# A change to a kernel

A Trainium2 kernel in Tile for eight cores. Each change is traced through the code before it is run; then its result is given, and at the end why.

## The inputs

From the reference program:

~~~python
D_MODEL = 1024
BATCH = 1
SEQ = 1024
DEPTH = 1
N_META = 16
GRID_W = 64
EPS = 1e-6
MLA_HEADS = 8
MLA_NOPE = 128
MLA_ROPE = 64
MLA_V = 128
MLA_Q_RANK = 256
MLA_KV_RANK = 256
MLA_WIDTH = MLA_HEADS * MLA_V
ROPE_BASE = 10000.0
Q_BLOCK = 128
NA_HEADS = 16
NA_HEAD_DIM = 64
NA_WIDTH = NA_HEADS * NA_HEAD_DIM
NA_WIN_R = 8
NA_WIN_C = 16
D_INNER = MLA_WIDTH + NA_WIDTH
IN_SIZES = (MLA_Q_RANK, MLA_KV_RANK, MLA_ROPE, MLA_WIDTH, NA_WIDTH, NA_WIDTH, NA_WIDTH, NA_WIDTH)
D_IN_PROJ = sum(IN_SIZES)
kernel_name = "hybrid_mla_neighbourhood_attention_encoder_layer"
_drawn_inputs = setup_float32
def setup_float32(seed: int = 0) -> dict:
    key = jax.random.key(0)
    ks = jax.random.split(key, 20)
    f32 = jnp.float32
    def nrm(k, shape, scale):
        return jax.random.normal(k, shape, f32) * scale
    def gain(k, shape):
        return 1.0 + 0.05 * jax.random.normal(k, shape, f32)
    return {
        "x": jax.random.normal(ks[0], (BATCH, SEQ, D_MODEL), f32),
        "meta_tokens": nrm(ks[1], (N_META, D_MODEL), 1.0),
        "norm_w": gain(ks[2], (DEPTH, D_MODEL)),
        "w_in": nrm(ks[3], (DEPTH, D_MODEL, D_IN_PROJ), D_MODEL ** -0.5),
        "q_lat_norm_w": gain(ks[4], (DEPTH, MLA_Q_RANK)),
        "kv_lat_norm_w": gain(ks[5], (DEPTH, MLA_KV_RANK)),
        "w_uq": nrm(ks[6], (DEPTH, MLA_Q_RANK, MLA_HEADS * (MLA_NOPE + MLA_ROPE)), MLA_Q_RANK ** -0.5),
        "w_ukv": nrm(ks[7], (DEPTH, MLA_KV_RANK, MLA_HEADS * (MLA_NOPE + MLA_V)), MLA_KV_RANK ** -0.5),
        "mla_qn_w": gain(ks[8], (DEPTH, MLA_NOPE)),
        "mla_qpe_w": gain(ks[9], (DEPTH, MLA_ROPE)),
        "mla_kn_w": gain(ks[10], (DEPTH, MLA_NOPE)),
        "mla_kpe_w": gain(ks[11], (DEPTH, MLA_ROPE)),
        "na_q_norm_w": gain(ks[12], (DEPTH, NA_HEAD_DIM)),
        "na_k_norm_w": gain(ks[13], (DEPTH, NA_HEAD_DIM)),
        "na_rel_bias": nrm(ks[14], (DEPTH, NA_HEADS, 2 * NA_WIN_R - 1, 2 * NA_WIN_C - 1), 0.5),
        "na_meta_bias": nrm(ks[15], (DEPTH, NA_HEADS, N_META), 0.5),
        "w_out": nrm(ks[16], (DEPTH, D_INNER, D_MODEL), D_INNER ** -0.5),
    }
def setup_float32(seed=0):
    import zlib
    import numpy as np
    out = dict(_drawn_inputs(seed))
    spreads = {}
    factors = {'norm_w': 7.907,
     'q_lat_norm_w': 8.0,
     'kv_lat_norm_w': 8.0,
     'mla_qn_w': 8.0,
     'mla_qpe_w': 8.0,
     'mla_kn_w': 8.0,
     'mla_kpe_w': 8.0,
     'na_q_norm_w': 8.0,
     'na_k_norm_w': 8.0,
     'na_meta_bias': 5.907}
    for name, (base, spread) in spreads.items():
        noise = np.random.default_rng([zlib.crc32(name.encode()), seed]).standard_normal(out[name].shape)
        drawn = base * np.exp(spread * noise) if base else spread * noise
        out[name] = jnp.asarray(drawn.astype(out[name].dtype))
    for name, factor in factors.items():
        out[name] = (out[name] * factor).astype(out[name].dtype)
    return out
def setup_inputs():
    return {k: jnp.asarray(v).astype(jnp.bfloat16) for k, v in setup_float32(0).items()}
~~~

## The kernel

This version passes the check below. Lines that stand in the diff are not repeated here, as marked.

~~~python
import numpy as np
import ml_dtypes
import concourse.bass as bass
from concourse import mybir
from concourse import replica_groups as RG
from contextlib import ExitStack
ALU = mybir.AluOpType
AF = mybir.ActivationFunctionType
AX = mybir.AxisListType
BF = mybir.dt.bfloat16
FH = mybir.dt.float16
F32 = mybir.dt.float32
EPS = 1e-6
ALL = [list(range(8))]
def input_shard_spec():
    C = ("core_a", "core_b", "hbm")
    return {
        "x": (None, C, None),
        "w_uq": (None, None, C),
        "w_ukv": (None, None, C),
        "na_rel_bias": (None, C, None, None),
        "na_meta_bias": (None, C, None),
    }
def _tables():
    pos = np.arange(1040, dtype=np.float64)
    inv = 10000.0 ** (-(np.arange(0, 64, 2, dtype=np.float64) / 64))
    ang = pos[:, None] * inv[None]
    cos, sin = np.cos(ang), np.sin(ang)
    rope = np.concatenate([cos, cos, -sin, sin], 1).astype(np.float32)
    ident = np.eye(128)
    anti = np.zeros((64, 192))
    for d in range(31):
        anti[d, 78 - d] = 1
        anti[32 + d, 142 - d] = 1
    c = np.arange(64)
    c0 = np.clip(c - 8, 0, 48)
    ok = (c[None, :] >= c0[:, None]) & (c[None, :] < c0[:, None] + 16)
    m = np.where(ok, 0.0, -30000.0)
    mask = np.concatenate([m, m], 0)
# ... lines 40 to 47 stand in the diff
    out = outs[0]
    rope_np, const_np = _tables()
    rope_d = nc.inline_tensor(rope_np, name="rope_tab")
    const_d = nc.inline_tensor(const_np, name="const_tab")
    sdma, gdma, adma = nc.sync.dma_start, nc.gpsimd.dma_start, nc.scalar.dma_start
    pid_s = nc.sync.partition_id()
    def bcast(src, n):
        return bass.AP(tensor=src.tensor, offset=src.offset, ap=[[0, 128], [1, n]])
    def row(src):
        return src.rearrange("(a b) -> a b", a=1)
    with ExitStack() as st:
        cp = st.enter_context(tc.sbuf_pool(name="const", bufs=1))
        wk = st.enter_context(tc.sbuf_pool(name="work", bufs=3))
        sp_ = st.enter_context(tc.psum_pool(name="s", bufs=4))
        tpp = st.enter_context(tc.psum_pool(name="tp", bufs=2))
        op_ = st.enter_context(tc.psum_pool(name="op", bufs=2))
        def T(shape, dt, name):
            return cp.tile(shape, dt, name=name)
        def S(shape=(128, 512)):
            return sp_.tile(list(shape), F32, name="s")
        def O(shape):
            return op_.tile(list(shape), F32, name="o")
        def TP(dt):
            return tpp.tile([128, 8, 128], dt, name="tp")
# ... lines 72 to 188 stand in the diff
            nc.vector.tensor_scalar(wq2[:, 1:2], vec[:, 6:7], vec[:, 7:8], 8.0, ALU.mult, ALU.mult)
# ... lines 190 to 268 stand in the diff
            nc.gpsimd.tensor_copy(XI[:, hh, 0:576], Xf[:, hh, 3 * 64:12 * 64])
            nc.gpsimd.tensor_copy(XI[:, hh, 576:592], mb[:, hh, :])
# ... lines 271 to 293 stand in the diff
            nc.vector.tensor_reduce(ms[0:p], jk[0:p], AX.X, ALU.add)
            r = wk.tile([128, 4], F32, name="r4")
            nc.gpsimd.tensor_tensor(r[0:p], ms[0:p], mhalf[0:p, 0:4], op=ALU.pow)
            nc.vector.tensor_tensor(dst.rearrange("p (a b) -> p a b", b=64), pb.rearrange("p (a b) -> p a b", b=64),
                                    r[0:p].unsqueeze(2).to_broadcast([p, 4, 64]), op=ALU.mult)
# ... lines 299 to 305 stand in the diff
            nc.scalar.copy(Vx[64:80, i, :, 0:64], vm_src)
        tp = TP(FH)
# ... lines 308 to 327 stand in the diff
                    nc.tensor.transpose(tp[:, i, :], qkn[:, t - 3 + i, 0:128], identh)
                    nc.tensor.transpose(tp[:, 4 + i, :], qkn[:, t - 3 + i, 128:256], identh)
                sl = slice((t - 3) * 128, (t + 1) * 128)
# ... lines 331 to 336 stand in the diff
        mq = T([128, 9, 2, 128], FH, "mq")
        qpr = T([128, 8, 64], F32, "qpr")
        def up_proj(t):
            p = 128 if t < 8 else 16
            src = every[:, t] if t < 8 else msn
            jk = jkm[t % 2]
            pb = S([128, 448])
            if t < 8:
                for b in range(2):
                    nc.tensor.matmul(pb[:, 0:192], lhsT=src[:, b, :], rhs=wuq[:, b, :], start=b == 0, stop=b == 1)
            for b in range(2):
                mm = nc.tensor.matmul(pb[0:p, 192:448], lhsT=src[:, 2 + b, 0:p], rhs=wukv[:, b, :], start=b == 0, stop=b == 1)
            if t == 0:
                for d in late2:
                    after(mm, d)
            ms = wk.tile([128, 4], F32, name="ms4")
            r = wk.tile([128, 4], F32, name="r4")
            qk = pb[:, 0:384].rearrange("p (a b) -> p a b", b=192)[:, :, 0:128]
            if t < 8:
                nc.scalar.activation(jk[:, 0:2, 0:128], qk, AF.Square)
                nc.scalar.activation(jk[:, 2, 0:64], pb[:, 128:192], AF.Square)
                nc.vector.tensor_reduce(ms[:, 0:3], jk[:], AX.X, ALU.add)
                nc.gpsimd.tensor_tensor(r[:, 0:3], ms[:, 0:3], mhalf[:, 0:3], op=ALU.pow)
                nc.vector.tensor_tensor(mq[:, t], qk, r[:, 0:2].unsqueeze(2).to_broadcast([128, 2, 128]), op=ALU.mult)
                nc.scalar.activation(qpr[:, t, :], pb[:, 128:192], AF.Copy, scale=r[:, 2:3])
            else:
                nc.scalar.activation(jk[0:p, 1, 0:128], pb[0:p, 192:320], AF.Square)
                nc.vector.tensor_reduce(ms[0:p, 1:2], jk[0:p, 1, :], AX.X, ALU.add)
                nc.gpsimd.tensor_tensor(r[0:p, 1:2], ms[0:p, 1:2], mhalf[0:p, 0:1], op=ALU.pow)
                nc.vector.tensor_scalar(mq[0:p, t, 1, :], pb[0:p, 192:320], r[0:p, 1:2], None, ALU.mult)
            nc.scalar.copy(Vm[0:p, t, 0:128], pb[0:p, 320:448])
            if t == 8:
                tp = TP(FH)
                nc.tensor.transpose(tp[:, 0, 0:16], mq[0:16, 8, 1, :], identh[0:16, 0:16])
                nc.vector.tensor_copy(knT[:, 1024:1040], tp[:, 0, 0:16])
            elif t % 4 == 3:
                rope_apply(qpe[:, t - 3:t + 1, 0:64], qpr[:, t - 3:t + 1, :], rope_q[:, t - 3:t + 1, :], 128, 4)
                sl = slice((t - 3) * 128, (t + 1) * 128)
                tp = TP(FH)
                for i in range(4):
                    nc.tensor.transpose(tp[:, i, :], mq[:, t - 3 + i, 0, :], identh)
                    nc.tensor.transpose(tp[:, 4 + i, :], mq[:, t - 3 + i, 1, :], identh)
                nc.vector.tensor_scalar(qnT[:, sl], tp[:, 0:4, :].rearrange("p a b -> p (a b)"), wq2[:, 0:1], None, ALU.mult)
                nc.scalar.copy(knT[:, sl], tp[:, 4:8, :].rearrange("p a b -> p (a b)"))
                tp = TP(FH)
                for i in range(4):
                    nc.tensor.transpose(tp[:, i, :], qpe[:, t - 3 + i, :], identh)
                nc.scalar.copy(qpT[:, sl], tp[:, 0:4, :].rearrange("p a b -> p (a b)"))
        yT = [T([128, 8, 128], BF, f"yT{i}") for i in range(2)]
        yr = [T([128, 8, 128], BF, f"yr{i}") for i in range(2)]
        cnt = {"i": 0, "e": 0}
        EDGE = {0: 7, 1: 5, 6: 3, 7: 1}
        def na_tile(t):
            edge = t in EDGE
            t0 = min(max(t - 2, 0), 4)
            lhs = qT[:, t * 128:(t + 1) * 128]
            o2 = O([128, 2, 65])
            sb2 = S([128, 2, 80])
            for hh in range(2):
                sa = S()
                nc.tensor.matmul(sa[:], lhsT=lhs, rhs=kTz[:, hh, t0 * 128:t0 * 128 + 512], start=True, stop=True)
                if not edge:
                    nc.tensor.matmul(sb2[:, hh, 0:64], lhsT=lhs, rhs=kTz[:, hh, t0 * 128 + 512:t0 * 128 + 576], start=True, stop=True)
                nc.tensor.matmul(sb2[:, hh, 64:80], lhsT=lhs, rhs=kTz[:, hh, 1024:1040], start=True, stop=True)
                sbias = wk.tile([128, 592], F32, name="sbias")
                nm = wk.tile([128, 3], F32, name="nm")
                if edge:
                    n = 528
                    b1, b2 = Xf[:, hh, EDGE[t] * 64:EDGE[t] * 64 + 512], mb[:, hh, :]
                    s2 = sb2[:, hh, 64:80]
                else:
                    n = 592
                    b1, b2 = XI[:, hh, 0:512], XI[:, hh, 512:592]
                    s2 = sb2[:, hh, :]
                nc.vector.tensor_tensor_reduce(sbias[:, 0:512], sa[:], b1, -1.0, 3.0e38, ALU.add, ALU.min, nm[:, 0:1])
                nc.vector.tensor_tensor_reduce(sbias[:, 512:n], s2, b2, -1.0, 3.0e38, ALU.add, ALU.min, nm[:, 1:2])
                nc.vector.tensor_tensor(nm[:, 2:3], nm[:, 0:1], nm[:, 1:2], op=ALU.min)
                if edge:
                    P = PNE[cnt["e"] % NP]
                    cnt["e"] += 1
                else:
                    P = PNI[cnt["i"] % NP]
                    cnt["i"] += 1
                nc.scalar.activation(P[:, 0:n], sbias[:, 0:n], AF.Exp, bias=nm[:, 2:3], scale=-1.0)
                tp = TP(BF)
                for j in range(5):
                    nc.tensor.transpose(tp[:, j, :], P[:, j * 128:(j + 1) * 128], ident)
                PT = wk.tile([128, 5, 128], BF, name="ptn")
                if hh == 0:
                    nc.vector.tensor_copy(PT[:], tp[:, 0:5, :])
                else:
                    nc.scalar.copy(PT[:], tp[:, 0:5, :])
                for j in range(5):
                    rhs = Vna[:, t0 + j, hh, :] if j < 4 else Vx[:, 4 if edge else t - 2, hh, :]
                    nc.tensor.matmul(o2[:, hh, :], lhsT=PT[:, j, :], rhs=rhs, start=j == 0, stop=j == 4)
            ri = wk.tile([128, 2], F32, name="ri")
            nc.vector.reciprocal(ri[:], o2[:, :, 64:65].rearrange("p a b -> p (a b)"))
            y = wk.tile([128, 128], BF, name="yn")
            yo = wk.tile([128, 128], F32, name="yo")
            for hh in range(2):
                nc.scalar.activation(yo[:, hh * 64:hh * 64 + 64], o2[:, hh, 0:64], AF.Copy, scale=ri[:, hh:hh + 1])
            nc.gpsimd.tensor_tensor(y[:], yo[:], gs[:, t, 128:256], op=ALU.mult)
            tp = TP(BF)
            last = nc.tensor.transpose(tp[:, 0, :], y[:], ident)
            nc.vector.tensor_copy(yT[0][:, t, :], tp[:, 0, :])
            return last
        smx = T([128, 8, 16], F32, "smx")
        nmx = T([128, 8], F32, "nmx")
        def mla_meta():
            ob = O([128, 8, 16])
            for t in range(8):
                ql = slice(t * 128, (t + 1) * 128)
                nc.tensor.matmul(ob[:, t, :], lhsT=qnT[:, ql], rhs=knT[:, 1024:1040], start=True, stop=False)
                nc.tensor.matmul(ob[:, t, :], lhsT=qpT[:, ql], rhs=msn[:, 4, :], start=False, stop=True)
            nc.scalar.copy(smx[:], ob[:])
            nc.vector.tensor_reduce(nmx[:], smx[:], AX.X, ALU.max, negate=True)
        def mla_tile(t):
            ql = slice(t * 128, (t + 1) * 128)
            sc = [S(), S()]
            for c in range(2):
                nc.tensor.matmul(sc[c][:], lhsT=qnT[:, ql], rhs=knT[:, c * 512:(c + 1) * 512], start=True, stop=False)
            for c in range(2):
                nc.tensor.matmul(sc[c][:], lhsT=qpT[:, ql], rhs=every[:, c * 4:(c + 1) * 4, 4, :], start=False, stop=True)
            nm = wk.tile([128, 3], F32, name="nm")
            for c in range(2):
                nc.vector.tensor_reduce(nm[:, c:c + 1], sc[c][:], AX.X, ALU.max, negate=True)
            nc.vector.scalar_tensor_tensor(nm[:, 2:3], nm[:, 0:1], nm[:, 1:2], nmx[:, t:t + 1], ALU.min, ALU.min)
            P = PM[t % 2]
            for c in range(2):
                nc.scalar.activation(P[:, c * 512:(c + 1) * 512], sc[c][:], AF.Exp, bias=nm[:, 2:3])
            nc.scalar.activation(P[:, 1024:1040], smx[:, t, :], AF.Exp, bias=nm[:, 2:3])
            PT = wk.tile([128, 9, 128], BF, name="ptm")
            for h in range(2):
                n = 4 + h
                tp = TP(BF)
                for j in range(n):
                    nc.tensor.transpose(tp[:, j, :], P[:, (h * 4 + j) * 128:(h * 4 + j + 1) * 128], ident)
                if h == 0:
                    nc.scalar.copy(PT[:, 0:4, :], tp[:, 0:4, :])
                else:
                    nc.vector.tensor_copy(PT[:, 4:9, :], tp[:, 0:5, :])
            o2 = O([128, 129])
            for j in range(9):
                nc.tensor.matmul(o2[:], lhsT=PT[:, j, :], rhs=Vm[:, j, :], start=j == 0, stop=j == 8)
            ri = wk.tile([128, 2], F32, name="ri")
            nc.vector.reciprocal(ri[:, 0:1], o2[:, 128:129])
            y = wk.tile([128, 128], BF, name="yn")
            yo = wk.tile([128, 128], F32, name="yo")
            nc.scalar.activation(yo[:], o2[:, 0:128], AF.Copy, scale=ri[:, 0:1])
            nc.gpsimd.tensor_tensor(y[:], yo[:], gs[:, t, 0:128], op=ALU.mult)
            tp = TP(BF)
            last = nc.tensor.transpose(tp[:, 0, :], y[:], ident)
            nc.vector.tensor_copy(yT[1][:, t, :], tp[:, 0, :])
            return last
        def a2a(i):
            with tc.collective(replica_groups=ALL, shared_outs=[yr[i][:]], sems=1) as cc:
# ... lines 493 to 508 stand in the diff
        with tc.issue_after(lastn.ins):
            pbs = [S([128, 256]) for q in range(4)]
            for q in range(4):
                for R in range(8):
                    nc.tensor.matmul(pbs[q][:], lhsT=yr[1][:, R, :], rhs=wo[:, R, q * 256:(q + 1) * 256], start=R == 0, stop=False)
        o_v = out[0].rearrange("(a p) b -> p a b", p=128)
        for q in range(4):
            pq = pbs[q][:]
            for R in range(8):
                nc.tensor.matmul(pq, lhsT=yr[0][:, R, :], rhs=wo[:, 8 + R, q * 256:(q + 1) * 256], start=False, stop=R == 7)
            nc.vector.tensor_tensor(res[q][:], pq, x_own[:, q * 256:(q + 1) * 256], op=ALU.add)
        with tc.collective(replica_groups=ALL, shared_outs=[fin], sems=4) as cc:
            for arm in tc.SwitchCoreId(engines=[mybir.EngineType.Pool], n=128):
                me = arm.logical % 8
                base = arm.logical - me
                dst = RG.logical_to_physical_core_id(base, 0)
                ad = RG.CoreAddress.from_physical(dst)
                masks = [RG.get_dma_mask_from_physical(RG.logical_to_physical_core_id(base + q, 0), dst) for q in range(8)]
                for q in range(4):
                    cc.remote_dma(finq[q][:, me, :], res[q][:], remote_sem=cc.sems[q], pid=ad.pnc, routing_id=ad.rid, dma_engine_mask=masks[me])
                if me == 0:
                    for q in range(4):
                        cc.wait_inc(cc.sems[q], sum(bin(m).count("1") for m in masks), acquire=[finq[q]])
        for q in range(4):
            sdma(out=o_v[:, :, q * 256:(q + 1) * 256], in_=finq[q])
~~~

## The check

Each version is built for the chip and then run in the instruction-level simulator with its race detector on. The run must end, and the outputs must be finite and agree with the reference within bounds. A version can fail by a data race, a semaphore race, a deadlock, NaN or inf, wrong values, a read of memory that it has not written, or a refusal by the build. The simulator fills memory that was never written with NaN and refuses most reads of bytes that still belong to an earlier tile. Tile gives a tile its slot at its first write; tiles of one tag take their slots in the order in which the code first writes them, while other ready work may be reordered; a deadlock over slots is found when the kernel is built.

## Change 1, to the kernel above

~~~diff
--- before.py
+++ after.py
@@ -40,8 +40,11 @@
     b = lambda a: np.ascontiguousarray(a).astype(ml_dtypes.bfloat16)
     anti_p = np.zeros((128, 192))
     anti_p[0:64] = anti
-    const = np.concatenate([b(ident), ident.astype(np.float16).view(ml_dtypes.bfloat16), b(mask), b(anti_p)], 1)
-    return rope, np.ascontiguousarray(const)
+    rope_m = np.zeros((128, 128), np.float32)
+    rope_m[0:16] = rope[0:16]
+    const = np.concatenate([b(ident), ident.astype(np.float16).view(ml_dtypes.bfloat16), b(mask), b(anti_p),
+                            rope_m.view(ml_dtypes.bfloat16)], 1)
+    return rope, np.ascontiguousarray(const).view(np.float32)
 def kernel(tc, ins, outs):
     nc = tc.nc
     w_in, w_out = ins["w_in"], ins["w_out"]
@@ -72,117 +75,152 @@
         def after(first, then):
             tc.add_manual_dep(then.ins, first.ins.name,
                               mybir.DependencyInfo(mybir.DependencyClass.Sync, mybir.DependencyReason.DATA))
+        E = mybir.EngineType
+        manual = tc.manual_schedule(engines={E.PE, E.DVE, E.Activation, E.Pool, E.SP})
+        manual.__enter__()
         x_own = T([128, 1024], BF, "x_own")
         sdma(out=x_own[:], in_=ins["x"][0])
-        const = T([128, 512], BF, "const")
-        adma(out=const[:], in_=const_d[:])
+        const_f = T([128, 384], F32, "const")
+        adma(out=const_f[:], in_=const_d[:])
+        const = const_f[:].bitcast(BF)
         ident = const[:, 0:128]
         identh = const[:, 128:256].bitcast(FH)
         mask = const[:, 256:320]
         anti = const[0:64, 320:512]
+        rope_m = const[0:16, 512:768].bitcast(F32).unsqueeze(1)
         nw8 = T([8, 128], BF, "nw8")
         sdma(out=nw8[:], in_=ins["norm_w"][0].rearrange("(k p) -> k p", p=128))
+        wl = T([128, 8, 576], BF, "wl")
+        w_v = w_in[0].rearrange("(k p) c -> p k c", p=128)
+        sdma(out=wl[:, 0:4, :], in_=w_v[:, 0:4, 0:576])
+        vst = T([8, 128], BF, "vst")
         rst = T([30, 64], BF, "rst")
         nc.vector.memset(rst[:], 0.0)
         rel_v = ins["na_rel_bias"][0].rearrange("h r c -> (h r) c")
         sdma(out=rst[:, 0:31], in_=rel_v)
         sdma(out=rst[:, 32:63], in_=rel_v)
-        wl = T([128, 8, 576], BF, "wl")
-        w_v = w_in[0].rearrange("(k p) c -> p k c", p=128)
-        for k in range(0, 8, 4):
-            sdma(out=wl[:, k:k + 4, :], in_=w_v[:, k:k + 4, 0:576])
+        sdma(out=wl[:, 4:8, :], in_=w_v[:, 4:8, 0:576])
+        sdma(out=vst[0:2, :], in_=ins["q_lat_norm_w"][0].rearrange("(k p) -> k p", p=128))
+        sdma(out=vst[2:4, :], in_=ins["kv_lat_norm_w"][0].rearrange("(k p) -> k p", p=128))
         rope_own = T([128, 1, 128], F32, "rope_own")
         sdma(out=rope_own[:, 0, :], in_=rope_d[bass.ds(pid_s * 128 + 16, 128), :])
-        pew = T([128, 2, 64], BF, "pew")
-        sdma(out=pew[:, 1, :], in_=bcast(ins["mla_kpe_w"][0], 64))
-        vst = T([8, 128], BF, "vst")
-        sdma(out=vst[0:2, :], in_=ins["q_lat_norm_w"][0].rearrange("(k p) -> k p", p=128))
-        sdma(out=vst[2:4, :], in_=ins["kv_lat_norm_w"][0].rearrange("(k p) -> k p", p=128))
         xm = T([16, 1024], BF, "xm")
-        sdma(out=xm[:], in_=ins["meta_tokens"][:])
+        adma(out=xm[:], in_=ins["meta_tokens"][:])
+        mb = T([128, 2, 16], BF, "mb")
+        sdma(out=mb[:].rearrange("p a b -> p (a b)"), in_=bcast(ins["na_meta_bias"][0].rearrange("a b -> (a b)"), 32))
         wn = T([128, 8, 640], BF, "wn")
         offs = [1600, 2624, 3648, 576, 4672]
         for g in range(3):
             sdma(out=wn[:, :, g * 128:(g + 1) * 128], in_=w_v[:, :, bass.ds(pid_s * 128 + offs[g], 128)])
-        sdma(out=vst[4:5, :], in_=row(ins["mla_qn_w"][0]))
-        sdma(out=vst[5:6, :], in_=row(ins["mla_kn_w"][0]))
-        for i, nm_ in ((6, "na_q_norm_w"), (7, "na_k_norm_w")):
-            w_ = ins[nm_][0]
-            sdma(out=vst[i:i + 1, :].rearrange("a (b c) -> a b c", b=2),
-                 in_=bass.AP(tensor=w_.tensor, offset=w_.offset, ap=[[64, 1], [0, 2], [1, 64]]))
-        rope_m = T([16, 1, 128], F32, "rope_m")
-        sdma(out=rope_m[:, 0, :], in_=rope_d[0:16, :])
-        mb = T([128, 2, 16], BF, "mb")
-        sdma(out=mb[:].rearrange("p a b -> p (a b)"), in_=bcast(ins["na_meta_bias"][0].rearrange("a b -> (a b)"), 32))
-        sdma(out=pew[:, 0, :], in_=bcast(ins["mla_qpe_w"][0], 64))
         wuq = T([128, 2, 192], BF, "wuq")
         wukv = T([128, 2, 256], BF, "wukv")
         rope_q = T([128, 8, 128], F32, "rope_q")
-        late1 = [sdma(out=wuq[:], in_=ins["w_uq"][0].rearrange("(k p) c -> p k c", p=128)),
+        late0 = [sdma(out=wuq[:], in_=ins["w_uq"][0].rearrange("(k p) c -> p k c", p=128)),
                  sdma(out=wukv[:], in_=ins["w_ukv"][0].rearrange("(k p) c -> p k c", p=128))]
+        late1 = []
         for g in range(3, 5):
             late1.append(sdma(out=wn[:, :, g * 128:(g + 1) * 128], in_=w_v[:, :, bass.ds(pid_s * 128 + offs[g], 128)]))
+        late1.append(sdma(out=rope_q[:], in_=rope_d[16:1040, :].rearrange("(t p) c -> p t c", p=128)))
         wo = T([128, 16, 1024], BF, "wo")
         wo_v = w_out[0].rearrange("(k p) c -> p k c", p=128)
-        late2 = [sdma(out=rope_q[:], in_=rope_d[16:1040, :].rearrange("(t p) c -> p t c", p=128))]
+        late2 = []
         for k in (0, 4, 8, 12):
             late2.append(sdma(out=wo[:, k:k + 4, :], in_=wo_v[:, k:k + 4, :]))
+        gdma(out=vst[4:5, :], in_=row(ins["mla_qn_w"][0]))
+        gdma(out=vst[5:6, :], in_=row(ins["mla_kn_w"][0]))
+        for i, nm_ in ((6, "na_q_norm_w"), (7, "na_k_norm_w")):
+            w_ = ins[nm_][0]
+            gdma(out=vst[i:i + 1, :].rearrange("a (b c) -> a b c", b=2),
+                 in_=bass.AP(tensor=w_.tensor, offset=w_.offset, ap=[[64, 1], [0, 2], [1, 64]]))
+        pew = T([128, 2, 64], BF, "pew")
+        gdma(out=pew[:, 1, :], in_=bcast(ins["mla_kpe_w"][0], 64))
+        gdma(out=pew[:, 0, :], in_=bcast(ins["mla_qpe_w"][0], 64))
+        mhalf = T([128, 16], F32, "mhalf")
+        nc.vector.memset(mhalf[:], -0.5)
         NP = 4
         PNI = [T([128, 640], BF, f"pni{i}") for i in range(NP)]
         PNE = [T([128, 640], BF, f"pne{i}") for i in range(NP)]
         PM = [T([128, 1152], BF, f"pm{i}") for i in range(2)]
         Vm = T([128, 9, 129], BF, "Vm")
         qpe = T([128, 8, 128], FH, "qpe")
-        for i in range(NP):
-            nc.gpsimd.memset(PNI[i][:, 592:640], 0.0)
-            nc.gpsimd.memset(PNE[i][:, 528:640], 0.0)
-        for i in range(2):
-            nc.gpsimd.memset(PM[i][:, 1040:1152], 0.0)
-        nc.gpsimd.memset(Vm[:, 8, :], 0.0)
-        nc.gpsimd.memset(Vm[:, 0:8, 128:129], 2.0)
-        nc.gpsimd.memset(Vm[0:16, 8, 128:129], 2.0)
-        nc.gpsimd.memset(qpe[:], 0.0)
-        mhalf = T([128, 16], F32, "mhalf")
-        nc.vector.memset(mhalf[:], -0.5)
-        def rsq(dst, src, n, p=128):
+        rrel = T([64, 2, 16], BF, "rrel")
+        lw = T([128, 5], F32, "lw")
+        kTz = T([128, 2, 1040], FH, "kTz")
+        Vna = T([128, 8, 2, 65], BF, "Vna")
+        Vx = T([128, 5, 2, 65], BF, "Vx")
+        gs = T([128, 8, 256], F32, "gs")
+        qkn = T([128, 9, 256], FH, "qkn")
+        jkn = [T([128, 4, 65], F32, f"jkn{i}") for i in range(2)]
+        jkm = [T([128, 3, 129], F32, f"jkm{i}") for i in range(2)]
+        nc.vector.memset(rrel[:], 0.0)
+        nc.vector.memset(lw[:, 4:5], 1.0)
+        nc.vector.memset(kTz[:], 0.0)
+        nc.vector.memset(Vna[:, :, :, 64:65], 2.0)
+        nc.vector.memset(Vx[:], 0.0)
+        nc.vector.memset(Vx[64:80, 0:4, :, 64:65], 2.0)
+        nc.vector.memset(Vx[0:16, 4, :, 64:65], 2.0)
+        def late_memsets():
+            for i in range(2):
+                nc.vector.memset(jkn[i][:, :, 64:65], 64 * EPS)
+                nc.vector.memset(jkm[i][:, 0:2, 128:129], 128 * EPS)
+                nc.vector.memset(jkm[i][:, 2, 64:128], 0.0)
+                nc.vector.memset(jkm[i][:, 2, 128:129], 64 * EPS)
+            for i in range(NP):
+                nc.vector.memset(PNI[i][:, 592:640], 0.0)
+                nc.vector.memset(PNE[i][:, 528:640], 0.0)
+            for i in range(2):
+                nc.vector.memset(PM[i][:, 1040:1152], 0.0)
+            nc.vector.memset(Vm[:, 8, :], 0.0)
+            nc.vector.memset(Vm[:, 0:8, 128:129], 2.0)
+            nc.vector.memset(Vm[0:16, 8, 128:129], 2.0)
+            nc.vector.memset(qpe[:], 0.0)
+        def eps_pow(dst, src, n, p=128):
             t_ = wk.tile([128, 16], F32, name="rsq_t")
             nc.vector.tensor_scalar(t_[0:p, 0:n], src, EPS, None, ALU.add)
             nc.gpsimd.tensor_tensor(dst, t_[0:p, 0:n], mhalf[0:p, 0:n], op=ALU.pow)
-        tp = TP(BF)
-        tpv = tp[:].rearrange("p a b -> p (a b)")
-        nc.tensor.transpose(tpv[:, 0:8], nw8[:], ident[0:8, 0:8])
-        nwT = T([128, 8], F32, "nwT")
-        nc.vector.tensor_copy(nwT[:], tpv[:, 0:8])
         sndh = T([128, 8, 128], FH, "sndh")
         hT = T([128, 8, 8, 128], FH, "hT")
         hm = T([128, 8, 16], FH, "hm")
-        def hidden(src, p, dst):
+        nwT = T([128, 8], F32, "nwT")
+        vec = T([128, 8], F32, "vec")
+        def rows_to_cols(src, p, n):
+            tp = TP(BF)
+            tpv = tp[:].rearrange("p a b -> p (a b)")
+            nc.tensor.transpose(tpv[0:n, 0:p], src, ident[0:p, 0:p])
+            return tpv
+        def h_stats(src, p):
             junk = cp.tile([128, 1024], BF, name="junk", tag="junk")
-            ssq = wk.tile([128, 2], F32, name="ssq")
+            ssq = T([128, 2], F32, f"ssq{p}")
             nc.scalar.activation(junk[0:p], src, AF.Square, scale=1.0 / 32, accum_out=ssq[0:p, 0:1])
-            rsq(ssq[0:p, 1:2], ssq[0:p, 0:1], 1, p)
-            h = cp.tile([128, 1024], FH, name="h", tag=f"h{p}")
+            return ssq
+        def h_norm(src, p, ssq):
+            eps_pow(ssq[0:p, 1:2], ssq[0:p, 0:1], 1, p)
+            h = T([128, 1024], FH, f"h{p}")
             nc.vector.tensor_scalar(h[0:p], src, ssq[0:p, 1:2], None, ALU.mult)
+            return h
+        def h_transpose(h, p, dst):
             for half in range(2):
                 tp = TP(FH)
                 for k in range(4):
                     kk = half * 4 + k
                     nc.tensor.transpose(tp[:, k, 0:p], h[0:p, kk * 128:(kk + 1) * 128], identh[0:p, 0:p])
-                ev = nc.vector.tensor_tensor(dst[:, half * 4:half * 4 + 4, :], tp[:, 0:4, 0:p],
+                nc.vector.tensor_tensor(dst[:, half * 4:half * 4 + 4, :], tp[:, 0:4, 0:p],
                                         nwT[:, half * 4:half * 4 + 4].unsqueeze(2).to_broadcast([128, 4, p]), op=ALU.mult)
-            return ev
-        evh = hidden(x_own[:], 128, sndh)
-        with tc.collective(replica_groups=ALL, shared_outs=[hT[:]], sems=1) as cc:
+        ssq = h_stats(x_own[:], 128)
+        nc.vector.tensor_copy(nwT[:], rows_to_cols(nw8[:], 8, 128)[:, 0:8])
+        h_ = h_norm(x_own[:], 128, ssq)
+        h_transpose(h_, 128, sndh)
+        ssqm = h_stats(xm[:], 16)
+        snd = T([128, 5, 128], FH, "snd")
+        every = T([128, 8, 5, 128], FH, "every")
+        msn = T([128, 5, 16], FH, "msn")
+        with tc.collective(replica_groups=ALL, shared_outs=[hT[:], every[:]], sems=2) as cc:
             inc = cc.remote_dma_broadcast_einops(hT[:], sndh[:], remote_sem=cc.sems[0], repeat="R p a f -> S p R a f")
             cc.wait_inc(cc.sems[0], inc, acquire=[hT[:]])
-        with tc.issue_after(evh.ins):
-            tp = TP(BF)
-            tpv = tp[:].rearrange("p a b -> p (a b)")
-            nc.tensor.transpose(tpv[:, 0:8], vst[:], ident[0:8, 0:8])
-            vec = T([128, 8], F32, "vec")
-            nc.vector.tensor_copy(vec[:], tpv[:, 0:8])
-            lw = T([128, 5], F32, "lw")
-            nc.vector.memset(lw[:, 4:5], 1.0)
+            rv = rows_to_cols(rst[:], 30, 64)[:, 0:30].rearrange("p (h i) -> p h i", h=2)
+            nc.vector.tensor_copy(rrel[0:32, :, 0:15], rv[0:32])
+            nc.vector.tensor_copy(rrel[32:64, :, 1:16], rv[32:64])
+            nc.vector.tensor_copy(vec[:], rows_to_cols(vst[:], 8, 128)[:, 0:8])
             nc.vector.tensor_copy(lw[:, 0:4], vec[:, 0:4])
             wq2 = T([128, 2], F32, "wq2")
             nc.vector.tensor_scalar(wq2[:, 0:1], vec[:, 4:5], vec[:, 5:6], 128 * 192 ** -0.5, ALU.mult, ALU.mult)
@@ -190,79 +228,92 @@
             pewf = T([128, 2, 64], F32, "pewf")
             nc.vector.tensor_scalar(pewf[:, 0, :], pew[:, 0, :], 8 * 192 ** -0.5, None, ALU.mult)
             nc.vector.tensor_copy(pewf[:, 1, :], pew[:, 1, :])
-        def rope_w(tab, w, n):
-            p = tab.shape[0]
-            nc.gpsimd.tensor_tensor(tab[:, :, 0:64], tab[:, :, 0:64], w.unsqueeze(1).to_broadcast([p, n, 64]), op=ALU.mult)
-            nc.gpsimd.tensor_tensor(tab[:, :, 64:96], tab[:, :, 64:96],
-                                    w[:, 32:64].unsqueeze(1).to_broadcast([p, n, 32]), op=ALU.mult)
-            nc.gpsimd.tensor_tensor(tab[:, :, 96:128], tab[:, :, 96:128],
-                                    w[:, 0:32].unsqueeze(1).to_broadcast([p, n, 32]), op=ALU.mult)
-        def rope_apply(dst, src, tab, p, n):
-            t1 = cp.tile([128, n, 64], F32, name=f"rope1_{n}", tag=f"rope1_{n}")
-            t2 = cp.tile([128, n, 64], F32, name=f"rope2_{n}", tag=f"rope2_{n}")
-            nc.vector.tensor_tensor(t1[0:p], src, tab[:, :, 0:64], op=ALU.mult)
-            nc.vector.tensor_tensor(t2[0:p, :, 0:32], src[:, :, 32:64], tab[:, :, 64:96], op=ALU.mult)
-            nc.vector.tensor_tensor(t2[0:p, :, 32:64], src[:, :, 0:32], tab[:, :, 96:128], op=ALU.mult)
-            nc.vector.tensor_tensor(dst, t1[0:p], t2[0:p], op=ALU.add)
-        rope_w(rope_own[:], pewf[:, 1, :], 1)
-        tp = TP(BF)
-        tpv = tp[:].rearrange("p a b -> p (a b)")
-        nc.tensor.transpose(tpv[0:64, 0:30], rst[:], ident[0:30, 0:30])
-        rrel = T([64, 2, 16], BF, "rrel")
-        nc.vector.memset(rrel[:], 0.0)
-        rv = tpv[:, 0:30].rearrange("p (h i) -> p h i", h=2)
-        nc.vector.tensor_copy(rrel[0:32, :, 0:15], rv[0:32])
-        nc.vector.tensor_copy(rrel[32:64, :, 1:16], rv[32:64])
-        X = T([128, 32, 64], BF, "X")
-        for q in range(4):
-            pb = S([128, 16, 32])
-            for kc in range(16):
-                o = 63 - (q * 16 + kc)
-                nc.tensor.matmul(pb[:, kc, :], lhsT=anti[:, o:o + 128], rhs=rrel[:].rearrange("p a b -> p (a b)"), start=True, stop=True)
-            nc.vector.tensor_tensor(X[:, :, q * 16:(q + 1) * 16].rearrange("p a k -> p k a"), pb[:],
-                                    mask[:, q * 16:(q + 1) * 16].unsqueeze(2).to_broadcast([128, 16, 32]), op=ALU.add)
-        snd = T([128, 5, 128], FH, "snd")
-        every = T([128, 8, 5, 128], FH, "every")
-        msn = T([128, 5, 16], FH, "msn")
-        def latents(lhs, p, ropetab, dst, with_q):
-            pb = S()
-            pk = O([128, 64])
-            c0 = 0 if with_q else 256
-            for k in range(8):
-                l = lhs[:, k, :]
-                nc.tensor.matmul(pb[0:p, c0:512], lhsT=l, rhs=wl[:, k, c0:512], start=k == 0, stop=k == 7)
-                nc.tensor.matmul(pk[0:p], lhsT=l, rhs=wl[:, k, 512:576], start=k == 0, stop=k == 7)
-            ms = wk.tile([128, 3], F32, name="lat_ms")
-            tot = wk.tile([128, 3], F32, name="lat_tot")
-            jk = wk.tile([128, 256], F32, name="jk256")
-            i0 = 0 if with_q else 1
-            for i, (src, n) in enumerate([(pb[0:p, 0:256], 256), (pb[0:p, 256:512], 256), (pk[0:p], 64)]):
-                if i >= i0:
-                    sq = nc.scalar.activation(jk[0:p, 0:n], src, AF.Square, scale=n ** -0.5, accum_out=ms[0:p, i:i + 1])
-            rsq(tot[0:p, i0:3], ms[0:p, i0:3], 3 - i0, p)
-            ln = T([128, 640], FH, f"lat_n{p}")
-            nc.vector.memset(ln[0:p, 576:640], 0.0)
-            if with_q:
-                nc.vector.tensor_scalar(ln[0:p, 0:256], pb[0:p, 0:256], tot[0:p, 0:1], None, ALU.mult)
-            nc.scalar.activation(ln[0:p, 256:512], pb[0:p, 256:512], AF.Copy, scale=tot[0:p, 1:2])
-            kp = wk.tile([128, 1, 64], F32, name="kp")
-            nc.vector.tensor_scalar(kp[0:p, 0, :], pk[0:p], tot[0:p, 2:3], None, ALU.mult)
-            rope_apply(ln[0:p, 512:576].unsqueeze(1), kp[0:p], ropetab, p, 1)
-            tp = TP(FH)
-            b0 = 0 if with_q else 2
-            for i in range(b0, 5):
-                nc.tensor.transpose(tp[:, i, 0:p], ln[0:p, i * 128:(i + 1) * 128], identh[0:p, 0:p])
-            ev = nc.vector.tensor_tensor(dst[:, b0:5, :], tp[:, b0:5, 0:p], lw[:, b0:5].unsqueeze(2).to_broadcast([128, 5 - b0, p]), op=ALU.mult)
-            return sq, ev
-        sq, ev = latents(sndh, 128, rope_own[:], snd, True)
-        for d in late1:
-            after(sq, d)
-        with tc.collective(replica_groups=ALL, shared_outs=[every[:]], sems=1) as cc:
-            inc = cc.remote_dma_broadcast_einops(every[:], snd[:], remote_sem=cc.sems[0], repeat="R p a f -> S p R a f")
-            cc.wait_inc(cc.sems[0], inc, acquire=[every[:]])
-        hidden(xm[:], 16, hm)
-        rope_w(rope_m[:], pewf[0:16, 1, :], 1)
-        latents(hm, 16, rope_m[:], msn, False)
+            def rope_w(dst, tab, w, n):
+                p = tab.shape[0]
+                nc.vector.tensor_tensor(dst[:, :, 0:64], tab[:, :, 0:64], w.unsqueeze(1).to_broadcast([p, n, 64]), op=ALU.mult)
+                nc.vector.tensor_tensor(dst[:, :, 64:96], tab[:, :, 64:96],
+                                        w[:, 32:64].unsqueeze(1).to_broadcast([p, n, 32]), op=ALU.mult)
+                nc.vector.tensor_tensor(dst[:, :, 96:128], tab[:, :, 96:128],
+                                        w[:, 0:32].unsqueeze(1).to_broadcast([p, n, 32]), op=ALU.mult)
+            def rope_apply(dst, src, tab, p, n):
+                t1 = cp.tile([128, n, 64], F32, name=f"rope1_{n}", tag=f"rope1_{n}")
+                t2 = cp.tile([128, n, 64], F32, name=f"rope2_{n}", tag=f"rope2_{n}")
+                nc.vector.tensor_tensor(t1[0:p], src, tab[:, :, 0:64], op=ALU.mult)
+                nc.vector.tensor_tensor(t2[0:p, :, 0:32], src[:, :, 32:64], tab[:, :, 64:96], op=ALU.mult)
+                nc.vector.tensor_tensor(t2[0:p, :, 32:64], src[:, :, 0:32], tab[:, :, 96:128], op=ALU.mult)
+                nc.vector.tensor_tensor(dst, t1[0:p], t2[0:p], op=ALU.add)
+            rope_w(rope_own[:], rope_own[:], pewf[:, 1, :], 1)
+            rmw = T([16, 1, 128], F32, "rmw")
+            rope_w(rmw[:], rope_m, pewf[0:16, 1, :], 1)
+            def lat_mm(lhs, p, with_q):
+                pb = S()
+                pk = O([128, 64])
+                c0 = 0 if with_q else 256
+                for k in range(8):
+                    nc.tensor.matmul(pb[0:p, c0:512], lhsT=lhs[:, k, :], rhs=wl[:, k, c0:512], start=k == 0, stop=k == 7)
+                    nc.tensor.matmul(pk[0:p], lhsT=lhs[:, k, :], rhs=wl[:, k, 512:576], start=k == 0, stop=k == 7)
+                return pb, pk
+            def lat_stats(pb, pk, p, with_q):
+                ms = T([128, 3], F32, f"lat_ms{p}")
+                tot = T([128, 3], F32, f"lat_tot{p}")
+                jk = wk.tile([128, 256], F32, name="jk256")
+                i0 = 0 if with_q else 1
+                for i, (src, n) in enumerate([(pb[0:p, 0:256], 256), (pb[0:p, 256:512], 256), (pk[0:p], 64)]):
+                    if i >= i0:
+                        sq = nc.scalar.activation(jk[0:p, 0:n], src, AF.Square, scale=n ** -0.5, accum_out=ms[0:p, i:i + 1])
+                eps_pow(tot[0:p, i0:3], ms[0:p, i0:3], 3 - i0, p)
+                return tot, sq
+            def lat_norm(pb, pk, tot, p, ropetab, with_q):
+                ln = T([128, 640], FH, f"lat_n{p}")
+                nc.vector.memset(ln[0:p, 576:640], 0.0)
+                nc.scalar.activation(ln[0:p, 256:512], pb[0:p, 256:512], AF.Copy, scale=tot[0:p, 1:2])
+                kp = T([128, 1, 64], F32, f"kp{p}")
+                nc.vector.tensor_scalar(kp[0:p, 0, :], pk[0:p], tot[0:p, 2:3], None, ALU.mult)
+                if with_q:
+                    nc.vector.tensor_scalar(ln[0:p, 0:256], pb[0:p, 0:256], tot[0:p, 0:1], None, ALU.mult)
+                rope_apply(ln[0:p, 512:576].unsqueeze(1), kp[0:p], ropetab, p, 1)
+                return ln
+            def lat_tr(ln, p, dst, with_q):
+                tp = TP(FH)
+                b0 = 0 if with_q else 2
+                for i in range(b0, 5):
+                    nc.tensor.transpose(tp[:, i, 0:p], ln[0:p, i * 128:(i + 1) * 128], identh[0:p, 0:p])
+                return nc.vector.tensor_tensor(dst[:, b0:5, :], tp[:, b0:5, 0:p],
+                                               lw[:, b0:5].unsqueeze(2).to_broadcast([128, 5 - b0, p]), op=ALU.mult)
+            X = T([128, 32, 64], BF, "X")
+            def toep_mm(q):
+                pb = S([128, 16, 32])
+                for kc in range(16):
+                    o = 63 - (q * 16 + kc)
+                    nc.tensor.matmul(pb[:, kc, :], lhsT=anti[:, o:o + 128], rhs=rrel[:].rearrange("p a b -> p (a b)"), start=True, stop=True)
+                return pb
+            def toep_ev(q, pb):
+                nc.vector.tensor_tensor(X[:, :, q * 16:(q + 1) * 16].rearrange("p a k -> p k a"), pb[:],
+                                        mask[:, q * 16:(q + 1) * 16].unsqueeze(2).to_broadcast([128, 16, 32]), op=ALU.add)
+            pb, pk = lat_mm(sndh, 128, True)
+            late_memsets()
+            hm_ = h_norm(xm[:], 16, ssqm)
+            tpb = [toep_mm(0), toep_mm(1)]
+            tot, sq = lat_stats(pb, pk, 128, True)
+            for d in late0:
+                after(sq, d)
+            toep_ev(0, tpb[0])
+            ln = lat_norm(pb, pk, tot, 128, rope_own[:], True)
+            toep_ev(1, tpb[1])
+            h_transpose(hm_, 16, hm)
+            ev = lat_tr(ln, 128, snd, True)
+            for d in late1:
+                after(ev, d)
+            inc = cc.remote_dma_broadcast_einops(every[:], snd[:], remote_sem=cc.sems[1], repeat="R p a f -> S p R a f")
+            cc.wait_inc(cc.sems[1], inc, acquire=[every[:]])
+        tpb = [toep_mm(2), toep_mm(3)]
+        toep_ev(2, tpb[0])
+        toep_ev(3, tpb[1])
+        pb, pk = lat_mm(hm, 16, False)
+        tot, sq = lat_stats(pb, pk, 16, False)
+        ln = lat_norm(pb, pk, tot, 16, rmw[:], False)
+        lat_tr(ln, 16, msn, False)
+        manual.__exit__(None, None, None)
         Xf = X[:].rearrange("p (h i) k -> p h (i k)", h=2)
         XI = T([128, 2, 592], BF, "XI")
         for hh in range(2):
@@ -271,23 +322,6 @@
             nc.gpsimd.memset(XI[0:64, hh, 512:576], -30000.0)
             nc.gpsimd.memset(XI[64:128, hh, 0:64], -30000.0)
         qT = T([128, 1024], FH, "qT")
-        kTz = T([128, 2, 1040], FH, "kTz")
-        nc.vector.memset(kTz[:], 0.0)
-        Vna = T([128, 8, 2, 65], BF, "Vna")
-        nc.vector.memset(Vna[:, :, :, 64:65], 2.0)
-        Vx = T([128, 5, 2, 65], BF, "Vx")
-        nc.vector.memset(Vx[:], 0.0)
-        nc.vector.memset(Vx[64:80, 0:4, :, 64:65], 2.0)
-        nc.vector.memset(Vx[0:16, 4, :, 64:65], 2.0)
-        gs = T([128, 8, 256], F32, "gs")
-        qkn = T([128, 9, 256], FH, "qkn")
-        jkn = [T([128, 4, 65], F32, f"jkn{i}") for i in range(2)]
-        jkm = [T([128, 3, 129], F32, f"jkm{i}") for i in range(2)]
-        for i in range(2):
-            nc.vector.memset(jkn[i][:, :, 64:65], 64 * EPS)
-            nc.vector.memset(jkm[i][:, 0:2, 128:129], 128 * EPS)
-            nc.vector.memset(jkm[i][:, 2, 64:128], 0.0)
-            nc.vector.memset(jkm[i][:, 2, 128:129], 64 * EPS)
         def qk_norm(pb, p, jk, dst):
             nc.scalar.activation(jk[0:p, :, 0:64], pb.rearrange("p (a b) -> p a b", b=64), AF.Square)
             ms = wk.tile([128, 4], F32, name="ms4")
@@ -299,7 +333,7 @@
         pb = S()
         for k in range(8):
             nc.tensor.matmul(pb[0:16, 0:384], lhsT=hm[:, k, :], rhs=wn[:, k, 0:384], start=k == 0, stop=k == 7)
-        qk_norm(pb[0:16, 0:256], 16, jkn[0], qkn[0:16, 8, :])
+        qk_norm(pb[0:16, 0:256], 16, jkn[1], qkn[0:16, 8, :])
         vm_src = pb[0:16, 256:384].rearrange("p (h d) -> p h d", h=2)
         nc.scalar.copy(Vx[0:16, 4, :, 0:64], vm_src)
         for i in range(4):
@@ -308,20 +342,14 @@
         nc.tensor.transpose(tp[:, 0, 0:16], qkn[0:16, 8, 128:256], identh[0:16, 0:16])
         nc.vector.tensor_copy(kTz[0:64, 0, 1024:1040], tp[0:64, 0, 0:16])
         nc.vector.tensor_copy(kTz[64:128, 1, 1024:1040], tp[64:128, 0, 0:16])
-        def in_proj(t):
+        def in_qkv(t):
             pb = S()
-            pg = O([128, 256])
             for k in range(8):
-                lhs = hT[:, t, k, :]
-                nc.tensor.matmul(pb[:, 0:384], lhsT=lhs, rhs=wn[:, k, 0:384], start=k == 0, stop=k == 7)
-                nc.tensor.matmul(pg[:], lhsT=lhs, rhs=wn[:, k, 384:640], start=k == 0, stop=k == 7)
+                nc.tensor.matmul(pb[:, 0:384], lhsT=hT[:, t, k, :], rhs=wn[:, k, 0:384], start=k == 0, stop=k == 7)
             qk_norm(pb[:, 0:256], 128, jkn[t % 2], qkn[:, t, :])
             nc.scalar.copy(Vna[:, t, :, 0:64], pb[:, 256:384].rearrange("p (h d) -> p h d", h=2))
             if t >= 4:
                 nc.gpsimd.tensor_copy(Vx[0:64, t - 4, :, :], Vna[0:64, t, :, :])
-            th = wk.tile([128, 256], F32, name="th")
-            nc.scalar.activation(th[:], pg[:], AF.Tanh, scale=0.5)
-            nc.vector.scalar_tensor_tensor(gs[:, t, :], th[:], 1.0, pg[:], ALU.add, ALU.mult)
             if t % 4 == 3:
                 tp = TP(FH)
                 for i in range(4):
@@ -331,6 +359,13 @@
                 nc.vector.tensor_scalar(qT[:, sl], tp[:, 0:4, :].rearrange("p a b -> p (a b)"), wq2[:, 1:2], None, ALU.mult)
                 nc.vector.tensor_copy(kTz[0:64, 0, sl], tp[0:64, 4:8, :].rearrange("p a b -> p (a b)"))
                 nc.scalar.copy(kTz[64:128, 1, sl], tp[64:128, 4:8, :].rearrange("p a b -> p (a b)"))
+        def in_g(t):
+            pg = O([128, 256])
+            for k in range(8):
+                nc.tensor.matmul(pg[:], lhsT=hT[:, t, k, :], rhs=wn[:, k, 384:640], start=k == 0, stop=k == 7)
+            th = wk.tile([128, 256], F32, name="th")
+            nc.scalar.activation(th[:], pg[:], AF.Tanh, scale=0.5)
+            return nc.vector.scalar_tensor_tensor(gs[:, t, :], th[:], 1.0, pg[:], ALU.add, ALU.mult)
         qnT = T([128, 1024], FH, "qnT")
         qpT = T([128, 1024], FH, "qpT")
         knT = T([128, 1040], FH, "knT")
@@ -493,16 +528,22 @@
                 inc = cc.remote_dma_broadcast_einops(yr[i][:], yT[i][:], remote_sem=cc.sems[0], rearrange="R p S f -> S p R f")
                 cc.wait_inc(cc.sems[0], inc, acquire=[yr[i][:]])
         for t in range(4):
-            in_proj(t)
-        rope_w(rope_q[:], pewf[:, 0, :], 8)
+            in_qkv(t)
+        for t in range(4):
+            in_g(t)
+        rope_w(rope_q[:], rope_q[:], pewf[:, 0, :], 8)
         for t in [8] + list(range(8)):
             up_proj(t)
         mla_meta()
-        order = "M0 I4 N0 M1 I5 N1 M2 I6 M3 I7 N2 M4 N3 M5 N4 M6 N5 M7 A1 N6 N7 A0".split()
+        order = "M0 I4 N0 G4 M1 I5 N1 G5 M2 I6 G6 M3 I7 G7 N2 M4 N3 M5 N4 M6 N5 M7 A1 N6 N7 A0".split()
         for o in order:
-            last = {"M": mla_tile, "I": in_proj, "N": na_tile, "A": a2a}[o[0]](int(o[1]))
+            last = {"M": mla_tile, "I": in_qkv, "G": in_g, "N": na_tile, "A": a2a}[o[0]](int(o[1]))
             if o == "N7":
                 lastn = last
+            if o == "G5":
+                with tc.issue_after(last.ins):
+                    for i in range(2):
+                        nc.vector.memset(yr[i][:, 0, 0:2], 0.0)
         res = [T([128, 256], BF, f"res{c}") for c in range(4)]
         fin = hT[:].rearrange("p r k f -> p r (k f)").bitcast(BF)
         finq = [fin[:, :, q * 256:(q + 1) * 256] for q in range(4)]
~~~

### Trace

**Step 1. Hunks in order.**
- `_tables`: two-byte columns grow from 512 to 768 and are returned viewed as fp32; `rope_m` is packed in.
- Load section: `manual_schedule` over five engines opens; DMAs are reordered over SP, ACT and Pool; memsets move to DVE; `hidden`, `latents` and the Toeplitz loop are split; one collective with `sems=2` replaces two. Tags touched: "tp" (2 slots), "s" (4), "o" (2), "rsq_t", "jk256", "junk", "rope1_1".
- `kTz`, `Vna`, `Vx`, `jkn`, `jkm` allocations move up; meta `qk_norm` uses `jkn[1]`.
- `in_proj` splits into `in_qkv` and `in_g`.
- Main order gains G4 to G7; two memsets of `yr` after G5.

**Step 2. The constant table.** Columns: 128 + 128 + 64 + 192 = 512, plus 128 fp32 viewed as 256, total 768. That is 1536 bytes a row, or 384 fp32, the shape of `const_f`. `const[0:16, 512:768].bitcast(F32)` is [16,128], and `unsqueeze(1)` gives [16,1,128], as the old tile had. Could the fp32 view hold a NaN pattern on the way? Entries are 0, 1.0 (0x3F80 or 0x3C00) and -30000; paired halves never have an all-ones exponent. Source and destination are both fp32, so the ACT DMA does not cast, which the Trainium skill's page "DMA: Bandwidth & Descriptors" reserves for GpSimd.

**Step 3. Who writes each byte before its first read?** `vst`: rows 0 to 3 by `sdma`, row 4, row 5, rows 6 and 7 by `gdma`; the transpose reads all 8. `rst`: memset, then columns 0:31 and 32:63; columns 31 and 63 stay zero. `rrel`: memset to zero, later two copies. `lw`: column 4 memset, 0:4 copied. `pew`: both halves by `gdma`. `wl`: halves 0:4 and 4:8. `ln[576:640]`: memset in `lat_norm`. `rmw`: 0:64, 64:96, 96:128 written, all 128 columns. For p=16, `ms` and `tot` are used only at columns 1:3, which the loop and the pow write. `jkn`, `jkm`, the P pads, `Vm` and `qpe` are filled by `late_memsets()`, which is called after `lat_mm(sndh, ...)` and before any `qk_norm` or `up_proj`. `jkn[1]` has its epsilon column from the same loop. All covered.

**Step 4. PSUM slots under a fixed engine order.** "tp" first writes on PE: nw8, h half 0, h half 1, rst, vst, hm half 0, hm half 1, lat_tr, later lat_tr(16). With two slots, h half 1 needs the `nwT` copy; vst needs the release of h half 1; hm half 0 needs the two `rrel` copies; lat_tr needs hm half 0's DVE evacuation. On DVE those evacuations stand in the same order, each before anything that needs a later transpose. Does `toep_ev(1)` before the hm evacuation close a ring? Its matmuls precede the hm transposes on PE, so no.

"s": pb, toep 0, 1, 2, then toep 3 takes a slot that is already free: toep 0's last reader is `toep_ev(0)`, and pb's last readers are the ACT copy and the DVE multiply in `lat_norm`, all issued ahead of `lat_tr`. PE has already waited for `ln` there. `lat_mm(hm)` takes another slot that is free by then. "o": pk and second pk use two slots. No cycle.

**Step 5. SBUF rotation.** "rsq_t" has 3 slots and 4 uses; the fourth waits for the first pow, long past. "junk" and "rope1_1" have one slot; each second use follows a finished first on the same engine or its consumer. Growth is 160 bytes a partition net (const 512 more, the ssq, `lat_ms`, `lat_tot` and `kp` tiles 352 less); the sum against about 208 KiB is not taken here.

**Step 6. SP order and the back-pointing dependencies.** SP issues x, nw8, wl, rst, wl, vst, rope_own, mb, wn 0 to 2, then `late0`, `late1`, `late2`. `late0` waits on `sq`. `sq` needs x, nw8, wl and const, and by the fixed PE and ACT order also rst, vst and xm: each ahead on SP, or on ACT or Pool. `late1` waits on `ev`, which further needs rope_own, also ahead. `late2` waits on `mm` of `up_proj(0)`; that needs `wukv` (`late0`) and `every`, plus scheduling freedom. Does something behind `late2` on SP feed `mm`? The only printed later SP work is the output DMA. So run time has no cycle. One question stays: `late2` lies inside the manual region and `mm` outside. If closing the region were a fence, this would be a cycle; but the printed code shows only an order per engine. The Trainium skill does not say more.

**Step 7. The joint collective.** The first send goes on `cc.sems[0]`, with `wait_inc` acquiring `hT`; the second on `cc.sems[1]`, acquiring `every`. Distinct semaphores, so neither wait can be met by the other's increments. If Pool runs the waits in order, the hT wait precedes the pow for xm and for the latents. Is that a cross-core ring? As data, each core's hT send needs only its own `sndh`, whose pow precedes the send. So every core sends before it waits for `hT`; the second send depends only on a wait that is met. `hT` and `every` have no earlier local access. The first `hT` read, in `in_qkv`, and the `every` read, in `up_proj`, come after the acquires.

**Step 8. Operand legality.** `rope_w` is now DVE with two fp32 SBUF inputs, both starting at partition 0. `rv[32:64]` is a PSUM read into matching partitions. `toep_ev` and the lat_tr evacuation each take one PSUM tensor. The pow stays on Pool with SBUF operands only. The in-place `rope_own` multiplications are elementwise on equal patterns. The 16 `start=True` Toeplitz groups sit in one bank, but none accumulates over several matmuls, so the cleared bits on the PSUM page do no harm.

**Step 9. Main loop.** `gs[:, t]`: t = 0 to 3 by `in_g` before the order list; G4 to G7 precede M4 and N4. M0 reads `gs[:, 0, 0:128]`. N0 (t0=0) reads `kTz` 0:512, built at t=3; N2 reads 512:576, built at I7, which stands before N2; N7 reads after I7 too. `Vx[0:64, t-4]` is copied at I4 to I7, before N2. `rope_q` loads in `late1`, then is scaled before `rope_apply` in `up_proj(3)`.

**Step 10. The `yr` memsets.** `nc.vector.memset(yr[i][:, 0, 0:2], 0.0)` writes bytes that core 0's remote data later fills. Could it land after them? `last` at G5 is the returned DVE instruction, so `issue_after` is valid. The memset is traced before `a2a`, whose `shared_outs=[yr[i][:]]` declares these bytes. The final collective on `fin`, aliased to `hT`, depends on the same treatment: peers write only after local `hT` readers end. So the declared output orders the memset before the peers' writes, on every core.

**Step 11. Weighing.** No printed line yields unwritten bytes, a slot cycle or a wrong index. The riskiest new access is the `yr` memset, closed by `shared_outs=[yr[i][:]]`. The remaining doubt is a build deadlock between `late2` inside the manual region and `mm` after it, along with manual order around the collective. The forecast is a pass, with D as the main alternative.

Verdict before the run: it passes the check (chance of passing: 75 in 100).

### Result

The version passed the check.

## Why change 1 passed

A near version produced NaN or inf:

~~~text
concourse.bass_interp.WorkerFailure: Worker process crashed during simulation: 1 (exit code 1), 3 (exit code 1), 4 (exit code 1), 6 (exit code 1), 7 (exit code 1), 8 (exit code 1)
Worker 1 raised bass_rust.NonfiniteError: const_tab has 174 nan elements, 0.177001953125%
(The other workers' errors are in this exception's `raised`, and on stderr.)
~~~

From that version to this one:

~~~diff
--- before.py
+++ after.py
@@ -45,5 +45,5 @@
     const = np.concatenate([b(ident), ident.astype(np.float16).view(ml_dtypes.bfloat16), b(mask), b(anti_p),
                             rope_m.view(ml_dtypes.bfloat16)], 1)
-    return rope, np.ascontiguousarray(const)
+    return rope, np.ascontiguousarray(const).view(np.float32)
 def kernel(tc, ins, outs):
     nc = tc.nc
@@ -81,6 +81,7 @@
         x_own = T([128, 1024], BF, "x_own")
         sdma(out=x_own[:], in_=ins["x"][0])
-        const = T([128, 768], BF, "const")
-        adma(out=const[:], in_=const_d[:])
+        const_f = T([128, 384], F32, "const")
+        adma(out=const_f[:], in_=const_d[:])
+        const = const_f[:].bitcast(BF)
         ident = const[:, 0:128]
         identh = const[:, 128:256].bitcast(FH)
~~~

`rope_m` holds fp32 cos and sin values, and `rope_m.view(ml_dtypes.bfloat16)` splits each into two 16-bit halves. The low half is mantissa bits, and nothing keeps it from having an all-ones bf16 exponent. A cosine just under 1.0, such as bits 0x3F7FFFFF, has the low half 0xFFFF, a bf16 NaN.

The near version returned that table as bf16 and loaded it into a BF tile. The message "const_tab has 174 nan elements, 0.177001953125%" fits: 128 × 768 = 98304 elements, and 174 of them is that percentage. The message names no columns, but the identities, mask and anti-diagonal hold only ordinary finite patterns, and the high half of a finite fp32 is a finite bf16. The 174 can therefore only be low halves of rope entries.

This version returns `np.ascontiguousarray(const).view(np.float32)` and loads `const_f`, 384 fp32 wide. The rope entries are whole again. Every other pair takes its exponent from a finite bf16 half or an fp16 identity pattern, so each fp32 is finite. `const_f[:].bitcast(BF)` then recovers the narrow slices, and `rope_m` is bitcast back to F32 before any arithmetic.

The deciding rule: the simulator checks what a plain DMA, such as this load, reads for non-finite values, in the dtype of the view through which it is read. The load reads `const_d[:]` with no bitcast, so there that is the table's declared dtype. Whether a chip would mind those bits in a plain copy was not run.

The trace in hindsight. Step 2 decided it: it asked whether the fp32 view could hold a NaN, which is the right test of the load. Its list is false: "Entries are 0, 1.0 (0x3F80 or 0x3C00) and -30000". Columns 512:768 also hold the cos and sin of 16 rows; read as fp32 these are finite, so the close stands. Taken half by half, "paired halves never have an all-ones exponent" is false too: low halves of the rope entries do have one, as the near run shows, and only the high half sets the exponent of the fp32.

Step 7, "the hT wait precedes the pow for xm": by default `wait_inc` executes nothing and holds no engine; this core's later accesses of the acquired buffers wait, and no such access stands before the pow on Pool. For the same reason "the second send depends only on a wait that is met" is false: that send needs its own core's `snd`, and neither `wait_inc` holds it.

Step 11 names the `yr` memset as riskiest; the near run shows the table's dtype was the sharper edge. The result settles step 6's doubt about `late2` and the end of the manual region, which rested on a guess about the builder, and step 10's ordering of the `yr` memset.

To carry over. When a table of one dtype is packed into a constant declared in another, check every bit pattern in the dtype of each view through which it is read, which is the declared dtype where the read takes no bitcast, including the low halves of fp32 values; reading it as fp32 helps only if all the narrow pairs in that read are also finite fp32.
